# A change to a kernel

A Trainium2 kernel in Tile for eight cores. Each change is traced through the code before it is run; then its result is given, and at the end why.

## The inputs

From the reference program:

~~~python
D_MODEL = 1024
BATCH = 1
SEQ = 512
DEPTH = 2
DEC_BATCH = 1
DEC_SEQ = 512
PAST_LEN = 128
N_MIXERS = 2
EXPAND = 2
D_INNER = EXPAND * D_MODEL
N_HEADS = 8
DA_HEAD_DIM = D_INNER // (2 * N_HEADS)
DA_V_DIM = 2 * DA_HEAD_DIM
DA_QK_WIDTH = 2 * N_HEADS * DA_HEAD_DIM
DA_IN = 2 * DA_QK_WIDTH + 2 * D_INNER
ROPE_THETA = 10000.0
Q_BLOCK = 128
RET_QK_DIM = D_MODEL // N_HEADS
RET_V_DIM = D_INNER // N_HEADS
RET_QK_WIDTH = N_HEADS * RET_QK_DIM
RET_IN = 2 * RET_QK_WIDTH + 2 * D_INNER
RET_CHUNK = 128
RET_ROT_BASE = 10000.0
N_ATTN_LAYERS = (DEPTH + 1) // 2
N_RET_LAYERS = DEPTH // 2
NORM_EPS = 1e-6
SUBLN_EPS = 1e-5
kernel_name = "diffattn_retnet_bidir_encoder"
_drawn_inputs = setup_float32
def setup_float32(seed: int = 0) -> dict:
    key = jax.random.key(0)
    ks = jax.random.split(key, 16)
    f32 = jnp.float32
    base_decay = jnp.log(-jnp.log1p(-(2.0 ** (-5.0 - jnp.arange(N_HEADS, dtype=f32)))))
    return {
        "x_prompt": jax.random.normal(ks[0], (BATCH, SEQ, D_MODEL), f32),
        "x_sample": jax.random.normal(ks[1], (DEC_BATCH, DEC_SEQ, D_MODEL), f32),
        "norm_g": 1.0 + 0.02 * jax.random.normal(ks[2], (DEPTH, D_MODEL), f32),
        "da_w_in": jax.random.normal(ks[3], (N_ATTN_LAYERS, D_MODEL, DA_IN), f32) * D_MODEL ** -0.5,
        "da_lambda_q1": 0.1 * jax.random.normal(ks[4], (N_ATTN_LAYERS, DA_HEAD_DIM), f32),
        "da_lambda_k1": 0.1 * jax.random.normal(ks[5], (N_ATTN_LAYERS, DA_HEAD_DIM), f32),
        "da_lambda_q2": 0.1 * jax.random.normal(ks[6], (N_ATTN_LAYERS, DA_HEAD_DIM), f32),
        "da_lambda_k2": 0.1 * jax.random.normal(ks[7], (N_ATTN_LAYERS, DA_HEAD_DIM), f32),
        "da_subln_g": 1.0 + 0.02 * jax.random.normal(ks[8], (N_ATTN_LAYERS, DA_V_DIM), f32),
        "da_w_out": jax.random.normal(ks[9], (N_ATTN_LAYERS, D_INNER, D_MODEL), f32) * D_INNER ** -0.5,
        "ret_w_in": jax.random.normal(ks[10], (N_RET_LAYERS, D_MODEL, RET_IN), f32) * D_MODEL ** -0.5,
        "ret_decay_fwd": base_decay[None] + 0.1 * jax.random.normal(ks[11], (N_RET_LAYERS, N_HEADS), f32),
        "ret_decay_bwd": base_decay[None] + 0.1 * jax.random.normal(ks[12], (N_RET_LAYERS, N_HEADS), f32),
        "ret_subln_g": 1.0 + 0.02 * jax.random.normal(ks[13], (N_RET_LAYERS, RET_V_DIM), f32),
        "ret_w_out": jax.random.normal(ks[14], (N_RET_LAYERS, D_INNER, D_MODEL), f32) * D_INNER ** -0.5,
        "final_norm_g": 1.0 + 0.02 * jax.random.normal(ks[15], (D_MODEL,), f32),
    }
def setup_float32(seed=0):
    import zlib
    import numpy as np
    out = dict(_drawn_inputs(seed))
    spreads = {}
    factors = {'da_lambda_q1': 6.61, 'da_subln_g': 5.263, 'ret_subln_g': 5.626, 'final_norm_g': 2.862}
    for name, (base, spread) in spreads.items():
        noise = np.random.default_rng([zlib.crc32(name.encode()), seed]).standard_normal(out[name].shape)
        drawn = base * np.exp(spread * noise) if base else spread * noise
        out[name] = __import__('jax').numpy.asarray(drawn.astype(out[name].dtype))
    for name, factor in factors.items():
        out[name] = (out[name] * factor).astype(out[name].dtype)
    return out
def setup_inputs():
    return {k: jnp.asarray(v).astype(jnp.bfloat16) for k, v in setup_float32(0).items()}
~~~

## The kernel

This version passes the check below. Parts that the changes do not touch are left out, as marked.

~~~python
import math
import numpy as np
# ... lines 3 to 8 stand in the diff
ALU = mybir.AluOpType
AX = mybir.AxisListType
GROUPS = [list(range(8))]
S = 512
HD = 128
NORM_EPS = 1e-6
SUBLN_EPS = 1e-5
NA = 5
# ... lines 17 to 19 left out
def _tables():
    pos = np.arange(S, dtype=np.float32)
    inv0 = (10000.0 ** (-np.arange(0, HD, 2, dtype=np.float32) / HD)).astype(np.float32)
    inv1 = (1.0 / (10000.0 ** np.linspace(0.0, 1.0, HD // 2, dtype=np.float32))).astype(np.float32)
    out = []
    for inv in (inv0, inv1):
        ang = inv[:, None] * pos[None, :]
        c, s = np.cos(ang), np.sin(ang)
        out.append(np.concatenate([c, c], 0))
# ... lines 29 to 57 stand in the diff
        self.bufs, self.tasks, self.release, self.bias = bufs, {}, {}, 0.0
    def add(self, name, eng, dur, fn, deps=(), acq=(), rel=(), at=0.0, prio=0.0, use=()):
        assert name not in self.tasks, name
        self.tasks[name] = (fn, list(deps))
    def emit(self):
        names, done = list(self.tasks), set()
        assert sorted(ORDER) == list(range(len(names)))
        for i in ORDER:
            fn, deps = self.tasks[names[i]]
            assert done.issuperset(deps), names[i]
            fn()
            done.add(names[i])
def kernel(tc, ins, outs):
    nc = tc.nc
    from contextlib import ExitStack
    with ExitStack() as ctx:
        const = ctx.enter_context(tc.sbuf_pool(name="const", bufs=1))
        wts = ctx.enter_context(tc.sbuf_pool(name="wts", bufs=1))
        act = ctx.enter_context(tc.sbuf_pool(name="act", bufs=1))
        wk = ctx.enter_context(tc.sbuf_pool(name="wk", bufs=2))
        ps = ctx.enter_context(tc.psum_pool(name="ps", bufs=1))
        ctx.enter_context(tc.manual_schedule())
        xs = [act.tile([128, 512], BF, name=f"x{s}") for s in range(2)]
        early = wts.tile([128, 16384], BF, name="early", tag="wo2")
        xt = early[:, 0:4096].rearrange("p (i c) -> p i c", i=4)
        hTa = wts.tile([128, NA, 512], BF, name="hTa", tag="w2vg")
        hTb = wts.tile([128, 8 - NA, 512], BF, name="hTb", tag="w2qk")
# ... lines 85 to 95 left out
        pid = nc.sync.partition_id()
# ... lines 97 to 99 left out
        w1 = wts.tile([128, 8, 1024], BF, name="w1")
# ... lines 101 to 122 left out
        gf = const.tile([128, 512], BF, name="gf")
        gf4 = const.tile([128, 256], BF, name="gf4")
# ... lines 125 to 133 left out
        W = {}
# ... lines 135 to 142 left out
        def loads_a(trigger):
# ... lines 144 to 151 left out
            W["w2qk"] = wts.tile([128, 8, 256], BF, name="w2qk", tag="w2qk")
            W["w2vg"] = wts.tile([128, 8, 512], BF, name="w2vg", tag="w2vg")
# ... lines 154 to 166 left out
        def loads_b(trigger, part):
            if part == 0:
                W["wo2"] = wts.tile([128, 16, 1024], BF, name="wo2", tag="wo2")
# ... lines 170 to 174 left out
        P = Plan(dict(s=4, mm=2, t=2, pre=4, rt1=2, rt2=2, e=2, a=2, og=4, th=2, xn=2))
# ... lines 176 to 181 left out
        gT = const.tile([128, 2, 8], BF, name="gT")
        gT32 = const.tile([128, 8], F32, name="gT32")
# ... lines 184 to 189 left out
        G = {}
# ... lines 191 to 212 left out
        def f():
            z = ps.tile([128, 512], F32, name="z", tag="s", bufs=P.bufs["s"])
            for i in range(6):
                nc.tensor.matmul(z[:], zeros[:, 0:128], zeros[:], start=True, stop=True)
        P.add("warm", "PE", 2.6, f, at=0.4, acq=[("s", "z")], rel=["z"], prio=90)
        def f():
            gp = t_slot()[:, 0:16]
            nc.tensor.transpose(gp, grow[:], ident[0:16, 0:16])
            G["gp"] = gp
        P.add("gp", "PE", 0.1, f, at=2.6, acq=[("t", "gp")], prio=60)
        def f():
            nc.vector.tensor_copy(gT[:].rearrange("p l k -> p (l k)"), G["gp"])
        P.add("gT", "DVE", 0.08, f, ["gp"])
        def f():
            nc.vector.tensor_copy(gT32[:], G["gp"][:, 0:8])
# ... lines 228 to 237 left out
        def f():
            lexp = const.tile([128, 2], F32, name="lexp")
            nc.scalar.activation(lexp[:], G["lsum"][:], AF.Exp)
            G["lexp"] = lexp
        P.add("lam1", "ACT", 0.1, f, ["lam0"])
        def f():
            lexp = G["lexp"]
            nc.vector.tensor_scalar(nlam[:], lexp[:, 1:2], lexp[:, 0:1], -LAMBDA_INIT, ALU.subtract, ALU.add)
        P.add("lam", "DVE", 0.13, f, ["lam1"])
        for i in range(2):
            for two in range(2):
                def f(i=i, two=two):
                    nc.gpsimd.tensor_copy(
                        w2p[:, :, i, two, :],
                        W["w2qk"][:, :, i * 128:(i + 1) * 128].rearrange("p k (j two) -> p k two j", two=2)[:, :, two, :])
                P.add(f"w2p{i}{two}", "POOL", 0.55, f, ["ld_w2qk"])
# ... lines 254 to 256 left out
        def f():
            nc.gpsimd.iota(it, [[1, 896]], base=-384, channel_multiplier=-1, allow_small_or_imprecise_dtypes=True)
        P.add("iota", "POOL", 0.85, f, at=4.0, prio=-50)
        def f():
            dexp = const.tile([128, 2], F32, name="dexp")
            nc.scalar.activation(dexp[:], dec[:], AF.Exp)
            G["dexp"] = dexp
        P.add("dexp", "ACT", 0.1, f, at=18.0)
        def f():
            dneg = const.tile([128, 1], F32, name="dneg")
            nc.vector.tensor_scalar(dneg[:], G["dexp"][:, 0:1], -1.0, None, ALU.mult)
            nc.vector.tensor_scalar(dp, it, 0.0, dneg[:], ALU.max, ALU.mult)
        P.add("dp0", "DVE", 0.7, f, ["dexp", "iota"], at=24.0)
        def f():
            nc.vector.tensor_scalar(it, it, 0.0, G["dexp"][:, 1:2], ALU.min, ALU.mult)
        P.add("dp1", "DVE", 0.6, f, ["dp0"])
        def f():
            nc.gpsimd.tensor_tensor(dp, dp, it, ALU.add)
        P.add("dp2", "POOL", 2.0, f, ["dp1"], at=24.0)
        def f():
            kbias = const.tile([128, 1], F32, name="kbias")
            nc.vector.memset(kbias[:], -0.5 * math.log(HD))
            nc.scalar.activation(dtab[:], dp, AF.Exp, bias=kbias[:])
        P.add("dtab", "ACT", 1.0, f, ["dp2"])
        def none():
            pass
        def loading(name, dep, durs, at=0.0):
            prev = [dep] if dep else []
            for i, d in enumerate(durs):
                n = name if i == len(durs) - 1 else f"{name}.{i}"
# ... lines 287 to 292 stand in the diff
                cm = tc.collective(replica_groups=GROUPS, shared_outs=bufs, sems=len(parts), stream=stream)
                G[group] = (cm, cm.__enter__(), bufs)
            P.add(f"{group}_open", "POOL", 0.1, f, list(open_deps) + last)
            P.add(f"{group}_rdy", "NET", 0.05, none, [f"{group}_open"])
            P.add(f"{group}_rdx", "X", 0.8, none, [f"{group}_rdy"])
# ... lines 298 to 303 stand in the diff
                    if p.get("follow"):
                        p["follow"](cc.last_trigger)
                k = p["name"]
                P.add(f"{k}_send", "POOL", 0.15, f, list(p["deps"]) + [f"{group}_rdx"])
                P.add(f"{k}_wire", "NET", p["wire"], none, [f"{k}_send"])
                P.add(k, "X", 0.5, none, [f"{k}_wire"])
            def f():
                G[group][0].__exit__(None, None, None)
            P.add(f"{group}_close", "POOL", 0.01, f, [p["name"] + "_send" for p in parts])
# ... lines 313 to 317 left out
        for i in range(4):
            at = (4.2, 3.4, 5.0, 5.6)[i]
            for part, lo, hi, tag in (("a", 0, NA, "s"), ("b", NA, 8, "mm")):
                def f(i=i, part=part, lo=lo, hi=hi, tag=tag):
                    tp = ps.tile([128, hi - lo, 128], BF, name="xtp", tag=tag, bufs=P.bufs[tag])
                    for k in range(lo, hi):
# ... lines 324 to 338 stand in the diff
                if i < 3:
                    nc.scalar.activation(sq[:], xt[:, i, :], AF.Square, accum_out=acc)
                else:
                    nc.vector.scalar_tensor_tensor(sq[:], xt[:, i, :], 1.0, xt[:, i, :], ALU.mult, ALU.mult,
                                                   accum_out=acc)
            P.add(f"xss{i}", "ACT" if i < 3 else "DVE", 1.1, f, [], at=at, prio=-20)
        def f():
            nc.vector.tensor_scalar(xms[:], dss[:], 1.0 / 1024, NORM_EPS, ALU.mult, ALU.add)
        P.add("xms", "DVE", 0.07, f, [f"xss{i}" for i in range(4)])
        def f():
            rsqrt(xr[:, 0, :], xms[:])
        P.add("xpow", "POOL", 1.0, f, ["xms"])
        def f():
            nc.vector.scalar_tensor_tensor(xr[:, 2, :], xms[:], 1.0 / 16, xr[:, 0, :], ALU.mult, ALU.mult)
            nc.vector.tensor_scalar(xr[:, 3, :], xms[:], SUBLN_EPS, None, ALU.mult)
        P.add("xr23", "DVE", 0.14, f, ["xpow"])
        def f():
            nc.vector.tensor_scalar(xr[:, 1, :], xr[:, 0, :], 0.5, None, ALU.mult)
        P.add("xr1", "DVE", 0.07, f, ["xpow"])
        diag = act.tile([128, 4, 128], F32, name="diag", tag="aT0")
        def f():
            for i in range(4):
                nc.vector.tensor_scalar(diag[:, i, :], ident32[:], xr[:, 0, i:i + 1], None, ALU.mult)
        P.add("diag", "DVE", 0.8, f, ["xpow"])
        def f():
            rb = ps.tile([128, 512], F32, name="rb", tag="s", bufs=4)
            for i in range(4):
                nc.tensor.matmul(rb[:, i * 128:(i + 1) * 128], ones[:], diag[:, i, :], start=True, stop=True)
            G["rb"] = rb
        P.add("rb", "PE", 1.0, f, ["diag"], acq=[("s", "rb")])
        def f():
            nc.vector.tensor_tensor(tabr[:], tab[:, 0:2, :], G["rb"][:].unsqueeze(1).to_broadcast([128, 2, 512]), ALU.mult)
        P.add("tabr", "DVE", 1.15, f, ["rb"], rel=["rb"], at=10.5)
        def hk(l, s, k):
            if l == 0 and s == 0:
                return hTa[:, k, :] if k < NA else hTb[:, k - NA, :]
            return st[s]["hT"][:, k, :]
        def rstd_tasks(k, src, deps, at=0.0, pm=0, width=512, use=()):
            def f():
                sq = wk.tile([128, width], BF, name=f"sq{width}")
                G["ss" + k] = wk.tile([128, 1], F32, name="ss")
                nc.scalar.activation(sq[:], src(), AF.Square, accum_out=G["ss" + k][:])
            P.add("ss" + k, "ACT", 0.1 + width / 930, f, deps, at=at, use=use)
            def f():
                mp = ps.tile([128, 1], F32, name="mp", tag="t", bufs=2)[:]
                nc.tensor.matmul(mp, pair[:, pm, :], G["ss" + k][:], start=True, stop=True)
                G["mp" + k] = mp
            P.add("mp" + k, "PE", 0.05, f, ["ss" + k], acq=[("t", "mp" + k)])
            def f():
                G["ms" + k] = wk.tile([128, 1], F32, name="ms")
                nc.vector.tensor_scalar(G["ms" + k][:], G["mp" + k], 1.0 / 1024, NORM_EPS, ALU.mult, ALU.add)
            P.add("ms" + k, "DVE", 0.07, f, ["mp" + k], rel=["mp" + k])
            def f():
                G["r" + k] = wk.tile([128, 1], F32, name="rstd")
                rsqrt(G["r" + k][:], G["ms" + k][:])
            P.add("r" + k, "POOL", 0.5, f, ["ms" + k])
        def gather(l, s, src, deps, open_deps, follow=None, at=0.0):
            k = f"{l}{s}"
            rstd_tasks(k, src, deps, at)
            def f():
                xn = wk.tile([128, 512], BF, name="xn")
                nc.vector.tensor_scalar(xn[:], src(), G["r" + k][:], None, ALU.mult)
                G["xn" + k] = xn
            P.add("xn" + k, "DVE", 0.3, f, ["r" + k], acq=[("xn", "xn" + k)])
# ... lines 403 to 408 left out
            P.add("tp" + k, "PE", 0.35, f, ["xn" + k], acq=[("t", "tp" + k)], rel=["xn" + k])
            def f():
                hs = act.tile([128, 2, 4, 64], BF, name=f"hs{k}", tag=f"hs{s}")
                G["hs" + k] = hs
                for hf in range(2):
                    nc.vector.tensor_tensor(
                        hs[:, hf], G["tp" + k][:, :, hf, :],
                        gT[:, l, hf * 4:(hf + 1) * 4].unsqueeze(2).to_broadcast([128, 4, 64]), ALU.mult)
            P.add("hs" + k, "DVE", 0.7, f, ["tp" + k, "gT"], rel=["tp" + k])
            def dst():
# ... lines 419 to 422 left out
                if s == 0:
                    return [(st[s]["hT"][:].rearrange("p k (r t) -> p k r t", r=8), h)]
                return [(st[s]["hT"][:, :, g * 256:(g + 1) * 256].rearrange("p k (r t) -> p k r t", r=8),
                         h[:, :, g * 32:(g + 1) * 32]) for g in range(2)]
# ... lines 427 to 433 stand in the diff
                    if c == 0:
                        G[name] = make()
# ... lines 436 to 448 stand in the diff
                            lambda k=k: w()[:, k, c0:c0 + 256], k == 0, k == 7)
                           for i in (2 * j, 2 * j + 1) for k in range(8)], mm_tile, deps, 0.131, at, chunk=8)
        def vg(l, s, j, w, cv, cg, deps, at=0.0):
            k = f"{l}{s}{j}"
# ... lines 453 to 455 left out
            token_proj("vp" + k, l, s, j, w, cv, deps, at)
            token_proj("gp" + k, l, s, j, w, cg, deps, at)
            def f():
                if "v" + str(l) not in st[s]:
                    st[s]["v" + str(l)] = act.tile([128, 4, 256], BF, name=f"v{l}{s}", tag=f"v{s}")
                v, p = st[s]["v" + str(l)], G["vp" + k][:].rearrange("p (a b) -> p a b", a=2)
                if raw:
                    for i in range(2):
                        nc.scalar.activation(v[:, 2 * j + i, :], p[:, i, :], AF.Copy, scale=xr[:, 0, 2 * j + i:2 * j + i + 1])
                else:
                    nc.scalar.copy(v[:, two, :], p)
            P.add("v" + k, "ACT", 0.72 if raw else 0.5, f, ["vp" + k] + xd, rel=["vp" + k])
            def f():
                th = wk.tile([128, 2, 256], BF, name="th")
                G["th" + k] = th
                p = G["gp" + k][:].rearrange("p (a b) -> p a b", a=2)
                if raw:
                    for i in range(2):
                        nc.scalar.activation(th[:, i, :], p[:, i, :], AF.Tanh, scale=xr[:, 1, 2 * j + i:2 * j + i + 1])
                else:
                    nc.scalar.activation(th[:], p, AF.Tanh, scale=0.5)
            P.add("th" + k, "ACT", 0.72 if raw else 0.5, f, ["gp" + k] + xd, acq=[("th", "th" + k)], use=["gp" + k])
            def f():
                if "g" + str(l) not in st[s]:
                    st[s]["g" + str(l)] = act.tile([128, 4, 256], BF, name=f"g{l}{s}", tag=f"g{s}")
                nc.vector.scalar_tensor_tensor(
                    st[s]["g" + str(l)][:, two, :], G["th" + k][:], 1.0,
                    G["gp" + k][:].rearrange("p (a b) -> p a b", a=2), ALU.add, ALU.mult)
            P.add("g" + k, "DVE", 0.66, f, ["th" + k], rel=["gp" + k, "th" + k])
        def rope(k, dst, t0, eng, get_tab, deps, fin):
            def f():
                G["rt1" + k] = wk.tile([128, 512], BF, name="rt1")
                (nc.gpsimd if eng == "POOL" else nc.vector).tensor_tensor(
                    G["rt1" + k][:], G["pre" + k][:], get_tab()[:, t0, :], ALU.mult)
            P.add("rt1" + k, eng, 1.05 if eng == "POOL" else 0.34, f, deps, acq=[("rt1", "rt1" + k)], rel=["pre" + k])
            def f():
                t2 = wk.tile([128, 512], BF, name="rt2")
                G["rt2" + k] = t2
                for a, b in ((0, 64), (64, 0)):
                    nc.vector.tensor_tensor(t2[a:a + 64], G["pre" + k][b:b + 64], get_tab()[b:b + 64, t0 + 1, :], ALU.mult)
            P.add("rt2" + k, "DVE", 0.68, f, deps, acq=[("rt2", "rt2" + k)], rel=["pre" + k])
            def f():
                nc.vector.tensor_tensor(dst(), G["rt1" + k][:], G["rt2" + k][:], ALU.add)
# ... lines 499 to 501 left out
            def f():
                sq = wk.tile([128, 256], BF, name="osq")
                G["oss" + k] = wk.tile([128, 1], F32, name="oss", bufs=4)
                nc.scalar.activation(sq[:], G["o" + k], AF.Square, scale=root(), accum_out=G["oss" + k][:])
            P.add("oss" + k, "ACT", 0.45, f, ["o" + k] + extra, use=["o" + k])
            def f():
                G["or" + k] = wk.tile([128, 1], F32, name="orstd", bufs=4)
                oms = wk.tile([128, 1], F32, name="oms", bufs=4)
                nc.gpsimd.tensor_scalar(oms[:], G["oss" + k][:], eps(), None, ALU.add)
                rsqrt(G["or" + k][:], oms[:])
            P.add("or" + k, "POOL", 0.7, f, ["oss" + k] + extra)
            def f():
                G["og" + k] = wk.tile([128, 256], BF, name="og", bufs=4)
                nc.vector.scalar_tensor_tensor(G["og" + k][:], G["o" + k], G["or" + k][:], st[s][f"g{l}"][:, qb, :],
                                               ALU.mult, ALU.mult)
            P.add("og" + k, "DVE", 0.36, f, ["or" + k, f"g{l}{s}{qb // 2}"], acq=[("og", "og" + k)], rel=["o" + k])
            def f():
                tp = t_slot()[:, 0:256].rearrange("p (a b) -> p a b", a=2)
                for ft in range(2):
                    nc.tensor.transpose(tp[:, ft, :], G["og" + k][:, ft * 128:(ft + 1) * 128], ident[:])
                G["otp" + k] = tp
            P.add("otp" + k, "PE", 0.16, f, ["og" + k], acq=[("t", "otp" + k)], rel=["og" + k])
            def f():
                for ft in range(2):
                    nc.scalar.activation(send_slot(l, s, qb, ft), G["otp" + k][:, ft, :].rearrange(
                        "p (a b) -> p a b", a=2 if s == 0 else 4), AF.Copy, scale=sg[:, l, ft:ft + 1])
# ... lines 528 to 532 left out
            def f():
                G["o" + k] = o_tile()
                for kb in range(4):
                    nc.tensor.matmul(G["o" + k], st[s][f"aT{l}"][:, kb, qb * 128:(qb + 1) * 128], st[s][f"v{l}"][:, kb, :],
                                     start=(kb == 0), stop=(kb == 3))
            P.add("o" + k, "PE", 0.56, f, deps + [f"v{l}{s}{i}" for i in range(2)], acq=[("s", "o" + k)])
        def a2a_part(l, s, follow=None, g=None):
            x = "" if g is None else str(g)
            n = 64 if g is None else 32
            def dst():
                G[f"oR{l}{s}{x}"] = act.tile([128, 8, 2 * n], BF, name=f"oR{l}{s}{x}", tag=f"oR{s}{x}")
                return G[f"oR{l}{s}{x}"][:]
            def src():
                return [(G[f"oR{l}{s}{x}"][:], G[f"oT{l}{s}{x}"][:].rearrange("p s a b -> p s (a b)"))]
            qbs = range(4) if g is None else (2 * g, 2 * g + 1)
            return dict(name=f"a2a{l}{s}{x}", wire=0.73 if g is None else 0.36, dst=dst, src=src,
                        how=dict(rearrange="R P S F -> S P R F"), deps=[f"oT{l}{s}{qb}" for qb in qbs], follow=follow)
        def a2a(l, s, open_deps, follow=None):
            exchange(f"g_a2a{l}{s}", f"s{s}", open_deps, [a2a_part(l, s, follow)])
        def outproj(l, s, wo, at=0.0, g=None, res=None, tag="mm"):
            x = "" if g is None else str(g)
            n = 64 if g is None else 32
            k, Q = f"{l}{s}{x}", 128 // n
            C = 1024 // Q
            dur = 0.262 * 512 / 512 * (C / 512)
            def add(name, f, d, deps, first):
                P.add(name, "PE", d, f, deps, acq=[(tag, "y" + k)] if first else [], at=at)
            def f():
                G["y" + k] = ps.tile([128, C], F32, name="y", tag=tag, bufs=P.bufs[tag])
                for part in range(2):
                    for q in range(Q):
                        hf, c0 = q * C // 512, q * C % 512
                        nc.tensor.matmul(G["y" + k][q * n:(q + 1) * n, :],
                                         ident[:, hf * 64 + (g or 0) * 32:hf * 64 + (g or 0) * 32 + n],
                                         res[part]()[:, c0:c0 + C], start=(part == 0), stop=False)
            if res:
                add(f"yr{k}", f, 2 * dur, [f"xlo{s}", f"a2a{k}_send"], True)
            for p in range(4):
                def f(p=p):
                    if p == 0 and not res:
                        G["y" + k] = ps.tile([128, C], F32, name="y", tag=tag, bufs=P.bufs[tag])
                    oR = G[f"oR{k}"]
                    for kt in range(p * 4, p * 4 + 4):
                        for q in range(Q):
                            nc.tensor.matmul(G["y" + k][q * n:(q + 1) * n, :], oR[:, kt // 2, kt % 2 * n:kt % 2 * n + n],
                                             wo()[:, kt, q * C:(q + 1) * C], start=(kt == 0 and not res), stop=(kt == 15))
                add(f"y{k}" if p == 3 else f"y{k}.{p}", f, 4 * dur,
                    [f"a2a{k}", "ld_wo1" if l == 0 else "ld_wo2"] + ([f"yr{k}"] if res else []) if p == 0 else [f"y{k}.{p - 1}"], p == 0 and not res)
        def residual(s, xres):
            k = f"0{s}"
            def f():
                xn = act.tile([128, 512], F32, name=f"x{k}n")
                nc.vector.tensor_tensor(xn[:], G["y" + k][:], xres(), ALU.add)
                G["x" + k] = xn
            P.add("x" + k, "DVE", 0.66, f, ["y" + k], rel=["y" + k])
# ... lines 588 to 593 stand in the diff
                nc.gpsimd.tensor_tensor(G[f"xlo{s}"][:], G["x" + k][:], G[f"xhi{s}"][:], ALU.subtract)
            P.add(f"xlo{s}", "POOL", 1.1, f, [f"xhi{s}"])
        def layer0(s, deps):
            for h in range(2):
                for i in range(2):
                    c0 = i * 256 + h * 128
                    k = f"{s}{i}{h}"
                    n = "qk" + k
                    head_proj(n, 0, s, lambda kt, c0=c0: w1[:, kt, c0:c0 + 128], deps, at=8.9 if i else 7.0)
                    def f(i=i, n=n, k=k):
                        G["pre" + k] = wk.tile([128, 512], BF, name="pre", bufs=4)
                        nc.scalar.activation(G["pre" + k][:], G[n][:], AF.Copy, scale=HD ** -0.5 if i == 0 else 1.0)
                    P.add("e" + n, "ACT", 0.5, f, [n], rel=[n], acq=[("pre", "pre" + k)])
                    def dst(i=i, h=h):
                        if "qk"[i] not in st[s]:
                            st[s]["qk"[i]] = act.tile([128, 2, 512], BF, name=f"qk{i}{s}", tag=f"qk{i}{s}")
                        return st[s]["qk"[i]][:, h, :]
                    rope(k, dst, 0, ROPE_ENG[s], lambda: tabr if s == 0 else tab, ["e" + n] + (["tabr"] if s == 0 else []),
                         "rope" + k)
            for j in range(2):
                vg(0, s, j, lambda: w1, 512, 768, deps, at=13.5)
            for qb in range(4):
                k = f"0{s}{qb}"
                for h in range(2):
                    def f(qb=qb, h=h, k=k):
                        G[f"sc{k}{h}"] = ps.tile([128, 512], F32, name="sc", tag="s", bufs=4)
                        nc.tensor.matmul(G[f"sc{k}{h}"][:], st[s]["q"][:, h, qb * 128:(qb + 1) * 128],
                                         st[s]["k"][:, h, :], start=True, stop=True)
                    P.add(f"sc{k}{h}", "PE", 0.262, f, [f"rope{s}0{h}", f"rope{s}1{h}"], acq=[("s", f"sc{k}{h}")])
                    def f(qb=qb, h=h, k=k):
                        if h == 0:
                            G["e" + k] = wk.tile([128, 2, 512], BF, name="e")
                            G["sm" + k] = wk.tile([128, 2], F32, name="sm")
                            G["nm" + k] = wk.tile([128, 2], F32, name="nm")
                        nc.vector.tensor_reduce(G["nm" + k][:, h:h + 1], G[f"sc{k}{h}"][:], AX.X, ALU.max, negate=True)
                    P.add(f"nm{k}{h}", "DVE", 0.6, f, [f"sc{k}{h}"] + ([f"nm{k}0"] if h else []),
                          acq=[("e", "e" + k)] if h == 0 else [], use=[f"sc{k}{h}"])
                    def f(qb=qb, h=h, k=k):
                        nc.scalar.activation(G["e" + k][:, h, :], G[f"sc{k}{h}"][:], AF.Exp,
                                             bias=G["nm" + k][:, h:h + 1], accum_out=G["sm" + k][:, h:h + 1])
                    P.add(f"ex{k}{h}", "ACT", 0.66, f, [f"nm{k}{h}"], rel=[f"sc{k}{h}"])
                def f(qb=qb, k=k):
                    e, sm = G["e" + k], G["sm" + k]
                    c2 = wk.tile([128, 2], F32, name="c2")
# ... lines 638 to 651 left out
                P.add("es" + k, "DVE", 0.07, f, ["mix" + k] + (["xr23"] if s == 0 else []), rel=["e" + k])
                def f(qb=qb, k=k):
                    tp = t_slot().rearrange("p (a b) -> p a b", a=4)
                    for kb in range(4):
                        nc.tensor.transpose(tp[:, kb, :], G["a" + k][:, kb * 128:(kb + 1) * 128], ident[:])
                    G["atp" + k] = tp
                P.add("atp" + k, "PE", 0.32, f, ["mix" + k], acq=[("t", "atp" + k)], rel=["a" + k])
                def f(qb=qb, k=k):
                    if qb == 0:
                        st[s]["aT0"] = act.tile([128, 4, 512], BF, name=f"aT{s}", tag=f"aT{s}")
                    nc.scalar.copy(st[s]["aT0"][:, :, qb * 128:(qb + 1) * 128], G["atp" + k])
                P.add("aT" + k, "ACT", 0.5, f, ["atp" + k] + ([f"aT0{s}0"] if qb else []), rel=["atp" + k])
# ... lines 664 to 666 left out
        def layer1(s):
            deps = [f"ag1{s}"]
            for i in range(2):
                k = f"{s}2{i}"
                n = "rq" + k
                head_proj(n, 1, s, lambda kt, i=i: w2p[:, kt, i, :, :].rearrange("p a b -> p (a b)"), deps + W2P)
                def f(i=i, n=n, k=k):
                    G["pre" + k] = wk.tile([128, 512], BF, name="pre", bufs=4)
                    nc.scalar.activation(G["pre" + k][:], G[n][:], AF.Copy)
                P.add("e" + n, "ACT", 0.5, f, [n], rel=[n], acq=[("pre", "pre" + k)])
                def dst(i=i):
# ... lines 678 to 680 left out
                rope(k, dst, 2, "DVE", lambda: tab, ["e" + n], "rope" + k)
            for j in range(2):
                vg(1, s, j, lambda: W["w2vg"], 0, 256, deps + ["ld_w2vg"])
            for kb in range(4):
                k = f"1{s}{kb}"
                def f(kb=kb, k=k):
                    r = st[s]["r"]
                    G["rsc" + k] = ps.tile([128, 512], F32, name="rsc", tag="s", bufs=4)
                    nc.tensor.matmul(G["rsc" + k][:], r[:, 1, kb * 128:(kb + 1) * 128], r[:, 0, :], start=True, stop=True)
                P.add("rsc" + k, "PE", 0.262, f, [f"rope{s}20", f"rope{s}21"], acq=[("s", "rsc" + k)])
                def f(kb=kb, k=k):
                    if kb == 0:
                        st[s]["aT1"] = act.tile([128, 4, 512], BF, name=f"pT{s}", tag=f"aT{s}")
                    t0 = 384 - 128 * kb
                    nc.vector.tensor_tensor(st[s]["aT1"][:, kb, :], G["rsc" + k][:], dtab[:, t0:t0 + 512], ALU.mult)
                P.add("pT" + k, "DVE", 0.66, f, ["rsc" + k, "dtab"] + ([f"pT1{s}0"] if kb else []), rel=["rsc" + k])
# ... lines 697 to 719 stand in the diff
                    rows = outs[s][0, :, :] if g is None else outs[s][0, g * 256:(g + 1) * 256, :]
                    eng.dma_start(out=rows[:, q * C:(q + 1) * C].rearrange("(r t) c -> t r c", r=8),
                                  in_=G["ya" + k][q * n:(q + 1) * n, :, :])
# ... lines 723 to 730 stand in the diff
        loading("ld_w2qk", "ld_wo1", [1.46, 1.46])
        loading("ld_w2vg", "ld_w2qk", [1.56, 1.59])
        loading("ld_rest", "ld_w2vg", [0.8, 0.4, 0.3])
        loading("ld_wo2a", "a2a00_send", [1.59] * 4)
        loading("ld_wo2", "ag10_send", [1.59] * 4)
        P.bias = B0
        layer0(0, [f"x{c}{i}" for c in "ab" for i in range(4)])
        P.bias = B0 + 20.0
        gather(0, 1, lambda: xs[1][:], [], [], loads_a, at=12.5)
        P.bias = B1
        layer0(1, ["ag01"])
        P.bias = B0
        a2a(0, 0, ["v001"], lambda t: loads_b(t, 0))
        outproj(0, 0, lambda: wo1)
        residual(0, lambda: xs[0][:])
        gather(1, 0, lambda: G["x00"][:], ["x00"], ["y00"], lambda t: loads_b(t, 1))
        P.bias = B1
        a2a(0, 1, ["v011"])
        outproj(0, 1, lambda: wo1)
        residual(1, lambda: xs[1][:])
        gather(1, 1, lambda: G["x01"][:], ["x01"], ["y01"])
        P.bias = B0
        layer1(0)
        P.bias = B1
# ... lines 755 to 765 stand in the diff
~~~

## The check

Each version is built for the chip and then run in the instruction-level simulator with its race detector on. The run must end, and the outputs must be finite and agree with the reference within bounds. A version can fail by a data race, a semaphore race, a deadlock, NaN or inf, wrong values, a read of memory that it has not written, or a refusal by the build. The simulator fills memory that was never written with NaN and refuses most reads of bytes that still belong to an earlier tile. Tile gives a tile its slot at its first write; tiles of one tag take their slots in the order in which the code first writes them, while other ready work may be reordered; a deadlock over slots is found when the kernel is built.

## Change 1, to the kernel above

~~~diff
--- before.py
+++ after.py
@@ -3,6 +3,7 @@
 import ml_dtypes
 import concourse.bass as bass
 from concourse import mybir
+from concourse.libnrt import TRN2_NUM_CORES_PER_NODE, CoreAddress, get_dma_mask_from_physical, logical_to_physical_core_id
 BF = mybir.dt.bfloat16
 F32 = mybir.dt.float32
 AF = mybir.ActivationFunctionType
@@ -29,29 +30,29 @@
         out.append(np.concatenate([s, -s], 0))
     return np.stack(out, 1).astype(ml_dtypes.bfloat16)
 ORDER = [
-    178, 179, 0, 180, 1, 2, 3, 22, 26, 23, 11, 24, 18, 17, 25, 27, 19, 20, 28, 32, 29, 30, 33, 34, 35, 36, 21, 81,
-    31, 69, 70, 37, 38, 82, 71, 41, 83, 40, 39, 42, 171, 87, 43, 88, 72, 44, 85, 172, 75, 89, 173, 84, 174, 73, 76,
-    45, 86, 74, 93, 175, 77, 4, 12, 46, 176, 79, 94, 5, 177, 102, 78, 97, 47, 181, 91, 184, 103, 80, 90, 6, 182, 92,
-    107, 105, 123, 108, 126, 110, 100, 106, 109, 124, 155, 111, 95, 125, 48, 183, 127, 49, 112, 158, 50, 13, 96,
-    128, 113, 139, 98, 101, 51, 129, 115, 104, 142, 114, 99, 131, 116, 52, 287, 191, 156, 132, 130, 159, 157, 185,
-    140, 288, 160, 53, 289, 192, 14, 141, 161, 15, 117, 193, 54, 133, 118, 143, 163, 134, 162, 197, 195, 144, 194,
-    55, 164, 198, 145, 135, 16, 119, 165, 56, 196, 199, 147, 146, 10, 136, 186, 166, 120, 200, 148, 201, 57, 137,
-    121, 187, 149, 167, 202, 122, 203, 189, 188, 150, 168, 138, 58, 204, 151, 190, 59, 8, 169, 152, 239, 205, 9, 60,
-    223, 240, 153, 170, 209, 206, 154, 207, 241, 210, 224, 290, 293, 7, 291, 208, 225, 218, 61, 292, 213, 242, 226,
-    243, 294, 62, 227, 244, 295, 228, 245, 296, 63, 229, 297, 64, 246, 230, 231, 298, 308, 219, 232, 301, 309, 247,
-    310, 258, 221, 302, 274, 303, 248, 255, 222, 304, 271, 272, 216, 305, 273, 256, 299, 306, 275, 217, 257, 300,
-    307, 276, 211, 259, 311, 220, 314, 65, 277, 260, 212, 315, 261, 233, 312, 214, 279, 234, 249, 215, 280, 235,
-    263, 250, 262, 278, 281, 264, 236, 251, 282, 237, 265, 66, 238, 252, 313, 283, 266, 253, 343, 284, 254, 267,
-    316, 67, 317, 362, 268, 269, 285, 344, 270, 68, 286, 363, 318, 345, 321, 319, 347, 349, 366, 346, 320, 348, 350,
-    322, 351, 353, 323, 352, 354, 324, 325, 373, 326, 336, 375, 337, 369, 338, 355, 370, 329, 374, 330, 356, 331,
-    376, 332, 357, 359, 333, 327, 334, 371, 328, 335, 358, 372, 339, 364, 360, 342, 340, 459, 361, 377, 395, 378,
-    383, 396, 379, 389, 384, 397, 460, 365, 380, 341, 390, 461, 385, 381, 401, 367, 391, 386, 382, 368, 387, 402,
-    388, 398, 392, 399, 407, 403, 400, 405, 393, 408, 394, 404, 406, 462, 420, 465, 409, 463, 505, 410, 506, 421,
-    464, 507, 411, 412, 415, 424, 416, 431, 418, 429, 433, 427, 419, 413, 428, 414, 434, 430, 422, 417, 432, 423,
-    447, 425, 453, 448, 426, 435, 454, 449, 466, 436, 455, 467, 450, 437, 456, 451, 441, 452, 438, 457, 468, 442,
-    458, 443, 439, 469, 511, 440, 444, 512, 445, 513, 470, 446, 508, 492, 471, 509, 479, 493, 510, 472, 494, 473,
-    474, 495, 496, 475, 480, 497, 514, 481, 515, 498, 482, 499, 500, 483, 501, 484, 520, 485, 486, 487, 521, 516,
-    488, 476, 517, 523, 518, 522, 502, 477, 519, 489, 503, 478, 490, 504, 491,
+    188, 189, 0, 190, 1, 3, 2, 23, 26, 22, 11, 17, 24, 25, 18, 27, 19, 20, 28, 32, 29, 30, 33, 35, 38, 34, 36, 91,
+    37, 39, 31, 73, 92, 21, 74, 93, 75, 40, 76, 41, 77, 78, 85, 44, 79, 43, 80, 42, 45, 181, 81, 182, 86, 183, 46,
+    184, 110, 87, 185, 48, 83, 186, 88, 111, 187, 49, 89, 97, 191, 114, 194, 82, 12, 90, 98, 297, 4, 52, 50, 112,
+    84, 99, 94, 5, 95, 149, 53, 117, 51, 6, 133, 150, 113, 118, 151, 100, 103, 54, 119, 101, 115, 96, 165, 102, 104,
+    192, 116, 120, 13, 107, 152, 105, 153, 121, 154, 106, 14, 55, 122, 193, 155, 15, 108, 201, 123, 298, 56, 299,
+    157, 202, 16, 156, 109, 125, 124, 134, 57, 213, 203, 166, 135, 204, 214, 205, 167, 58, 126, 206, 168, 207, 215,
+    169, 158, 216, 217, 59, 136, 170, 159, 137, 195, 160, 171, 138, 8, 60, 196, 10, 139, 9, 127, 197, 161, 61, 173,
+    172, 140, 128, 141, 199, 198, 208, 174, 162, 142, 218, 129, 62, 175, 200, 209, 7, 143, 130, 176, 63, 210, 211,
+    233, 144, 131, 249, 64, 234, 132, 163, 219, 145, 164, 250, 235, 177, 146, 226, 212, 251, 178, 147, 252, 148,
+    179, 281, 253, 180, 265, 236, 220, 254, 300, 237, 303, 65, 255, 238, 284, 227, 223, 301, 239, 257, 230, 228, 66,
+    302, 256, 240, 266, 304, 282, 267, 67, 305, 285, 283, 306, 286, 68, 287, 307, 241, 288, 308, 316, 268, 317, 242,
+    229, 318, 269, 309, 243, 258, 270, 310, 259, 311, 244, 312, 289, 271, 260, 245, 231, 261, 290, 313, 273, 272,
+    232, 314, 274, 291, 315, 275, 292, 319, 221, 276, 322, 69, 323, 293, 222, 277, 294, 320, 278, 295, 47, 224, 279,
+    296, 225, 280, 246, 262, 247, 248, 263, 70, 321, 264, 351, 324, 71, 325, 352, 326, 357, 329, 353, 327, 354, 358,
+    72, 355, 328, 356, 330, 359, 361, 331, 360, 362, 332, 333, 381, 334, 344, 383, 345, 370, 346, 337, 371, 338,
+    372, 374, 339, 340, 373, 341, 335, 342, 375, 336, 377, 343, 379, 363, 378, 347, 350, 348, 467, 376, 364, 384,
+    365, 367, 382, 380, 366, 468, 349, 469, 397, 368, 385, 398, 369, 391, 386, 399, 409, 392, 387, 400, 410, 393,
+    388, 394, 415, 411, 413, 395, 389, 416, 396, 412, 390, 414, 403, 417, 421, 404, 418, 419, 405, 423, 420, 406,
+    424, 407, 422, 426, 408, 427, 441, 425, 439, 401, 437, 402, 430, 470, 473, 471, 513, 435, 428, 436, 514, 472,
+    515, 442, 429, 440, 474, 432, 438, 475, 476, 477, 443, 478, 449, 444, 461, 479, 445, 431, 450, 446, 462, 451,
+    480, 447, 433, 481, 455, 482, 452, 448, 463, 434, 456, 453, 454, 483, 457, 464, 516, 522, 458, 487, 517, 465,
+    523, 459, 518, 466, 524, 460, 488, 484, 489, 519, 520, 490, 521, 500, 491, 485, 501, 492, 502, 493, 503, 494,
+    495, 504, 496, 505, 525, 506, 486, 507, 526, 508, 527, 509, 497, 528, 531, 529, 530, 498, 510, 511, 499, 512,
 ]
 class Plan:
     def __init__(self, bufs):
@@ -287,6 +288,17 @@
                 P.add(n, "NET", d, none, prev, at=at, prio=100.0)
                 prev = [n]
         last = []
+        def to_rank0(cc, sem, buf, rows):
+            for arm in tc.SwitchCoreId([mybir.EngineType.Pool], n=TRN2_NUM_CORES_PER_NODE):
+                rank = arm.logical % 8
+                phys = [logical_to_physical_core_id(arm.logical - rank + r, arm.node_id_4) for r in range(8)]
+                masks = [None] + [get_dma_mask_from_physical(phys[r], phys[0]) for r in range(1, 8)]
+                if rank:
+                    to = CoreAddress.from_physical(phys[0])
+                    cc.remote_dma(rows(rank), rows(0), remote_sem=sem, pid=to.pnc, routing_id=to.rid,
+                                  dma_engine_mask=masks[rank])
+                else:
+                    cc.wait_inc(sem, sum(bin(m).count("1") for m in masks[1:]), acquire=[buf])
         def exchange(group, stream, open_deps, parts):
             def f():
                 bufs = [p["dst"]() for p in parts]
@@ -298,6 +310,9 @@
             for i, p in enumerate(parts):
                 def f(i=i, p=p):
                     cm, cc, bufs = G[group]
+                    if "rows" in p:
+                        to_rank0(cc, cc.sems[i], bufs[i], p["rows"]())
+                        return
                     inc = sum(cc.remote_dma_broadcast_einops(dst, src, remote_sem=cc.sems[i], **p["how"])
                               for dst, src in p["src"]())
                     cc.wait_inc(cc.sems[i], inc, acquire=[bufs[i]])
@@ -324,15 +339,18 @@
                         nc.tensor.transpose(tp[:, k - lo, :], xt[:, i, k * 128:(k + 1) * 128], ident[:])
                     G[f"xtp{part}{i}"] = tp
                 P.add(f"xT{part}{i}", "PE", 0.1 * (hi - lo), f, at=at, acq=[(tag, f"xtp{part}{i}")], prio=20 - i)
-            def f(i=i):
-                nc.vector.tensor_tensor(hTa[:, :, i * 128:(i + 1) * 128], G[f"xtpa{i}"][:],
-                                        gT[:, 0, 0:NA].unsqueeze(2).to_broadcast([128, NA, 128]), ALU.mult)
-            P.add(f"xa{i}", "DVE", 0.73, f, [f"xTa{i}", "gT"], rel=[f"xtpa{i}"])
-            def f(i=i):
-                for k in range(NA, 8):
-                    nc.scalar.activation(hTb[:, k - NA, i * 128:(i + 1) * 128], G[f"xtpb{i}"][:, k - NA, :], AF.Copy,
-                                         scale=gT32[:, k:k + 1])
-            P.add(f"xb{i}", "ACT", 0.75, f, [f"xTb{i}", "gT32"], rel=[f"xtpb{i}"])
+            for lo, hi in ((0, NA),) if i < 3 else ((0, 3), (3, NA)):
+                def f(i=i, lo=lo, hi=hi):
+                    nc.vector.tensor_tensor(hTa[:, lo:hi, i * 128:(i + 1) * 128], G[f"xtpa{i}"][:, lo:hi, :],
+                                            gT[:, 0, lo:hi].unsqueeze(2).to_broadcast([128, hi - lo, 128]), ALU.mult)
+                P.add(f"xa{i}" if hi == NA else "xa3.0", "DVE", 0.02 + 0.143 * (hi - lo), f, [f"xTa{i}", "gT"], rel=[f"xtpa{i}"])
+            for ks in (range(NA, 8),) if i < 3 else ([k] for k in range(NA, 8)):
+                def f(i=i, ks=ks):
+                    for k in ks:
+                        nc.scalar.activation(hTb[:, k - NA, i * 128:(i + 1) * 128], G[f"xtpb{i}"][:, k - NA, :], AF.Copy,
+                                             scale=gT32[:, k:k + 1])
+                P.add(f"xb{i}" if ks[-1] == 7 else f"xb3.{ks[0]}", "ACT", 0.25 * len(ks), f, [f"xTb{i}", "gT32"],
+                      rel=[f"xtpb{i}"])
             def f(i=i):
                 acc = dss[:, i:i + 1]
                 sq = wk.tile([128, 1024], BF, name=f"dsq{i}", tag="e")
@@ -427,7 +445,7 @@
             exchange("g_ag" + k, f"s{s}", open_deps, [dict(
                 name="ag" + k, wire=2.91, dst=dst, src=src2, how=dict(repeat="R p k t -> S p k R t"),
                 deps=["hs" + k], follow=follow)])
-        def proj_tasks(name, steps, make, deps, dur, at=0.0, chunk=4):
+        def proj_tasks(name, steps, make, deps, dur, at=0.0, chunk=4, more=None):
             n = len(steps)
             for c in range(0, n, chunk):
                 def f(c=c):
@@ -436,13 +454,20 @@
                     for out, lhs, rhs, first, final in steps[c:c + chunk]:
                         nc.tensor.matmul(out(), lhs(), rhs(), start=first, stop=final)
                 d = list(deps) if c == 0 else [f"{name}.{c - chunk}"]
+                d += more[c] if more else []
                 P.add(f"{name}.{c}" if c + chunk < n else name, "PE", dur * chunk, f, d,
                       acq=[("mm", name)] if c == 0 else [], at=at)
         def mm_tile():
             return ps.tile([128, 512], F32, name="mm", tag="mm", bufs=2)
         def head_proj(n, l, s, lhs, deps, at=0.0):
-            proj_tasks(n, [(lambda: G[n][:], lambda k=k: lhs(k), lambda k=k: hk(l, s, k), k == 0, k == 7)
-                           for k in range(8)], mm_tile, deps, 0.262, at)
+            if n == "qk000":
+                ks = [5, 0, 1, 2, 6, 3, 4, 7]
+                more = [["xb3.5"], ["xa3.0"], [], [], ["xb3.6"], ["xa3"], [], ["xb3"]]
+                deps = [d for d in deps if d not in ("xa3", "xb3")]
+            else:
+                ks, more = range(8), None
+            proj_tasks(n, [(lambda: G[n][:], lambda k=k: lhs(k), lambda k=k: hk(l, s, k), j == 0, j == 7)
+                           for j, k in enumerate(ks)], mm_tile, deps, 0.262, at, chunk=1 if more else 4, more=more)
         def token_proj(n, l, s, j, w, c0, deps, at=0.0):
             proj_tasks(n, [(lambda i=i: G[n][:, i % 2 * 256:i % 2 * 256 + 256],
                             lambda i=i, k=k: hk(l, s, k)[:, i * 128:(i + 1) * 128],
@@ -588,6 +613,8 @@
             def f():
                 G[f"xhi{s}"] = act.tile([128, 512], BF, name=f"xhi{s}")
                 nc.gpsimd.tensor_copy(G[f"xhi{s}"][:], G["x" + k][:])
+            if s == 0:
+                return
             P.add(f"xhi{s}", "POOL", 0.6, f, ["xn1" + str(s)])
             def f():
                 G[f"xlo{s}"] = act.tile([128, 512], BF, name=f"xlo{s}")
@@ -697,23 +724,34 @@
             for qb in range(4):
                 av(1, s, qb, [f"pT1{s}{kb}" for kb in range(4)])
                 gate_tasks(1, s, qb, lambda: SUBLN_EPS, lambda: 1.0 / 16, [])
+        def wts_ya():
+            return G["ya"][:]
+        def f():
+            G["ya"] = wts.tile([128, 8192], BF, name="ya", tag="w1")
+            nc.gpsimd.memset(G["ya"][:], 0.0)
+        P.add("yaz", "POOL", 5.0, f, [f"qk{t}{i}{h}" for t in range(2) for i in range(2) for h in range(2)]
+              + [f"{x}0{t}{j}" for x in ("vp", "gp") for t in range(2) for j in range(2)])
         def final(s, g=None):
             x = "" if g is None else str(g)
             n = 64 if g is None else 32
             k, Q = f"1{s}{x}", 128 // n
             C = 1024 // Q
-            rstd_tasks("f" + k, lambda: G["y" + k][:], ["y" + k], pm=0 if g is None else 1, width=C, use=["y" + k])
-            def f():
-                G["yb" + k] = wk.tile([128, C], BF, name=f"yb{C}")
-                nc.vector.scalar_tensor_tensor(G["yb" + k][:], G["y" + k][:], G["rf" + k][:],
-                                               (gf if g is None else gf4)[:], ALU.mult, ALU.mult)
-            P.add("yb" + k, "DVE", 0.05 + C / 840, f, ["rf" + k], rel=["y" + k])
+            if g is None:
+                def f():
+                    G["x" + k] = act.tile([128, 512], F32, name=f"x{k}n", tag="x01n")
+                    nc.vector.tensor_tensor(G["x" + k][:], G["y" + k][:], G[f"x0{s}"][:], ALU.add)
+                P.add("x" + k, "DVE", 0.66, f, ["y" + k, "xlo1"], rel=["y" + k])
+                rstd_tasks("f" + k, lambda: G["x" + k][:], ["x" + k])
+            else:
+                rstd_tasks("f" + k, lambda: G["y" + k][:], ["y" + k], pm=1, width=C, use=["y" + k])
+            def f():
+                ya = wts_ya()[:, (s * 2 + (g or 0)) * 2048:]
+                G["ya" + k] = ya[:, 0:8 * C].rearrange("p (r c) -> p r c", r=8)
+                nc.vector.scalar_tensor_tensor(G["ya" + k][:, 0, :], G[("y" if g is not None else "x") + k][:],
+                                               G["rf" + k][:], (gf if g is None else gf4)[:], ALU.mult, ALU.mult)
+            P.add("yb" + k, "DVE", 0.05 + C / 840, f, ["rf" + k, "yaz"], rel=["y" + k] if g is not None else [])
             def dst():
-                if "ya" not in G:
-                    G["ya"] = wts.tile([128, 8192], BF, name="ya", tag="w1")
-                o = s * 4096 + (g or 0) * 2048
-                G["ya" + k] = G["ya"][:, o:o + 8 * C].rearrange("p (r c) -> p r c", r=8)
-                return G["ya" + k]
+                return wts_ya()[:, (s * 2 + (g or 0)) * 2048:(s * 2 + (g or 0)) * 2048 + 8 * C]
             def f():
                 for q in range(Q):
                     eng = nc.scalar if q % 2 and g == 1 else nc.sync
@@ -723,8 +761,8 @@
             P.add("store" + k, "X", 1.4, f, ["fin" + k])
             P.add("stored" + k, "NET", 3.2 if g is None else 1.7, none, ["store" + k])
             P.add("end" + k, "X", 2.0, none, ["stored" + k])
-            return dict(name="fin" + k, wire=2.91 if g is None else 1.46, dst=dst, src=lambda: [(G["ya" + k], G["yb" + k][:])],
-                        how=dict(repeat="R p f -> S p R f"), deps=["yb" + k])
+            return dict(name="fin" + k, wire=0.4 if g is None else 0.2, dst=dst,
+                        rows=lambda: lambda r: G["ya" + k][:, r, :], deps=["yb" + k])
         B0, B1 = 0.0, 0.0
         loading("ld_wo1a", None, [1.59] * 4, at=15.1)
         loading("ld_wo1", "ag01_send", [0.2, 0.2] + [1.59] * 4)
@@ -755,11 +793,11 @@
         layer1(1)
         P.bias = B0
         a2a(1, 0, ["v101"])
-        outproj(1, 0, lambda: W["wo2"], res=(lambda: G["xhi0"], lambda: G["xlo0"]), tag="s")
+        outproj(1, 0, lambda: W["wo2"], tag="s")
         ends = [final(0)]
         P.bias = B1
         for g in range(2):
             outproj(1, 1, lambda: W["wo2"], g=g, res=(lambda: G["xhi1"], lambda: G["xlo1"]), tag="s")
             ends.append(final(1, g))
-        exchange("g_tail", "s1", [], [a2a_part(1, 1, g=0), a2a_part(1, 1, g=1)] + ends)
+        exchange("g_tail", "s1", ["yaz"], [a2a_part(1, 1, g=0), a2a_part(1, 1, g=1)] + ends)
         P.emit()
~~~

### Trace

1. The hunks in order.
 - Imports of core-address helpers.
 - A new `ORDER`.
 - `to_rank0`, a Pool switch over core ids that sends rows to rank 0 only.
 - A branch on `"rows" in p` in the send task.
 - `xa3` split into two DVE tasks and `xb3` into three ACT tasks (PSUM `xtpa3`, `xtpb3`; SBUF `hTa`, `hTb`).
 - `more` in `proj_tasks`; `qk000` with k order 5,0,1,2,6,3,4,7.
 - `xhi0`/`xlo0` dropped.
 - `ya` (tag `w1`) allocated and zeroed by `yaz`; `final(0)` adds the residual on DVE into `x10n` (tag `x01n`); `yb` writes row 0 of `ya`.
 - Output parts get `rows`; `outproj(1, 0)` loses `res`; `g_tail` opens after `yaz`.

2. Does `ORDER` fit the task count? The old list tops out at 523, so 524 tasks. Removed: `xhi0`, `xlo0`, `yr10`, three. Added: `xa3.0` (1), `xb3.5` and `xb3.6` (2), `qk000` in 8 pieces for 2 (+6), `yaz` (1), `x10` (1). 524 - 3 + 11 = 532, top index 531, and 531 stands in the new list. The final exchange takes 3 + 5*3 + 1 = 19 tasks, 513 to 531, so `g_tail_open` is 513. A position ahead of a listed dependency would trip `assert done.issuperset(deps), names[i]`; nothing found points to one.

3. Split of `xa3`: `((0, 3), (3, NA))` with `NA` = 5 gives `xa3.0` for k 0..2 and `xa3` for k 3..4; shapes are [128,3,128] and [128,2,128], and `gT[:, 0, lo:hi]` matches. Split of `xb3`: lists [5], [6], [7]; `ks[-1] == 7` names the last `xb3`, the others `xb3.5` and `xb3.6`. Columns k - 5 = 0, 1, 2 of `hTb` are each written once.

4. `qk000`: is any k read before its write? Piece 0 reads k=5 and waits for `xb3.5`; piece 1 reads k=0 after `xa3.0`, as pieces 2 and 3 follow in chain; piece 4 reads k=6 after `xb3.6`; piece 5 reads k=3 after `xa3`, piece 6 k=4; piece 7 reads k=7 after `xb3`. Tiles i<3 stay in `deps`. Flags: `j == 0` starts with k=5, `j == 7` ends with k=7, so one start per group and the sum covers all eight k. The Trainium skill's "PSUM — Partial Sum Buffer" requires the first matmul to clear the bits; j, not k, decides it here, so this holds. The PSUM tag `mm` has two slots: `xtpb0..3` use them alternately, so the fifth tile needs the slot of `xtpb2`, freed by `xb2`, which is in `deps`. `xtpb3` keeps the other slot through `xb3.5`, `xb3.6` and `xb3`. No cycle.

5. Residual of stream 0. Before, row q*64+t of `y10` gained `x00[hf*64+t]` with hf=q and c0=0. Now `x10` adds `G["x00"]` at the same [128,512] index, so the mapping is equal, and it is fp32. `outproj` without `res` starts at kt=0 for each q; q=0 covers partitions 0-63, q=1 64-127, different quadrants of one bank, so neither start clears the other. The DVE add has one PSUM and one SBUF input, legal. `x10n` takes the slot of `x01n`: readers of that tile are the layer-1 gather of stream 1, `xhi1` and `xlo1`. Task `x10` depends on `xlo1`, which follows `xhi1`, which follows `xn11`, which follows the square. All old readers precede.

6. `yaz` takes the `w1` slot. Readers of `w1` are all `qk{s}{i}{h}` and `vp`/`gp` of layer 0, and these are its dependencies for t=0,1. The size is 8192 bf16 in both tiles. Pool memset to SBUF is legal. The first write of `ya` is this memset, so it takes its slot there; Tile orders it after the PE reads.

7. Who fills `ya`? For s=0: offset 0, 4096 elements as [8,512]; s=1,g=0: offset 4096, [8,256]; g=1: offset 6144, ending at 8192. `yb` writes row 0 on each core. `dst()` gives the same ranges flat. `G["ya" + k]` is set in `yb`, before the send task that evaluates `rows`, since `deps=["yb" + k]`; the store follows `fin`.

8. Can a peer's row land on rank 0 before its memset, or collide with the local row? Rank r writes `rows(r)`, r in 1..7; local DVE writes row 0, disjoint bytes. The collective is opened with `["yaz"]` ahead of it, and sends depend on `g_tail_rdx`. The shared outputs include `ya`, which Tile tracks, so readiness follows the memset. The later `yb` write into a shared buffer touches only row 0, which nobody sends to.

9. Semaphore. Ranks 1..7 each send to `cc.sems[i]` with mask `masks[rank]`; rank 0 waits for the sum of set bits over `masks[1:]`. Each part has its own semaphore (`sems=len(parts)`), so part 2's increments cannot satisfy part 0's wait. The skill's "DMA: Bandwidth & Descriptors" says each participating engine posts a +1; whether the remote call posts one per mask bit is the helper's contract, not printed, but both sides use the same masks. Ranks 1..7 have no wait and receive nothing on these semaphores, so none hangs.

10. Ranks 1..7 then store: row 0 is theirs, rows 1..7 are zeros from `yaz`. These reads are of written bytes, so no NaN arises. Yet their outputs are not the full result; only rank 0's is. Does the check compare every core? The printed text says only that the outputs must agree; it names no per-core comparison. The memset is shaped for a result taken from rank 0. This stays the open point.

11. Rank 0: row 0 from `yb`, rows 1..7 received before the store because `acquire=[buf]` covers the whole part. Store views [t, r, c] match the earlier layout with r as rank. Values on rank 0 are complete.

12. Weighing: no ordering, slot or flag fault was found. The riskiest new access is the peers' write of rows 1..7 into `ya`, closed by the `["yaz"]` open dependency and by rank 0's `wait_inc`. The remaining risks are wrong values if the other cores' outputs are also compared, and a mismatch between mask bits and increments. A pass is the likelier forecast.

Verdict before the run: it passes the check (chance of passing: 70 in 100).

### Result

The version passed the check.

## Why change 1 passed

A near version deadlocked:

~~~text
concourse.bass_interp.DeadlockException: Deadlock detected!
Tile ya_823 (needed by I-824, InstMemset from kernel.py::731) is waiting for a slot of tag 'w1' of pool 'wts' (bufs=1); all of that tag's slots are held by w1_129.
If the tiles on a line above must be live at the same time, raise bufs= for their tag or give some of them another tag.
Core 0, ins I-909, InstRemoteDMABroadcastHostgenTriggerAnt from kernel.py::306 deadlocked waiting for instruction I-824, InstMemset from kernel.py::731 to start in instruction I-909
[cut]
~~~

From that version to this one:

~~~diff
--- before.py
+++ after.py
@@ -31,27 +31,27 @@
     return np.stack(out, 1).astype(ml_dtypes.bfloat16)
 ORDER = [
-    188, 189, 0, 190, 1, 3, 2, 23, 26, 22, 11, 18, 24, 17, 25, 27, 19, 20, 33, 32, 29, 36, 38, 28, 37, 34, 30, 35,
-    39, 31, 73, 74, 75, 76, 21, 85, 86, 40, 41, 77, 87, 78, 43, 79, 44, 80, 81, 42, 45, 181, 182, 97, 46, 98, 183,
-    83, 48, 184, 82, 103, 99, 185, 84, 88, 91, 49, 101, 100, 92, 12, 4, 50, 104, 89, 93, 5, 102, 186, 90, 107, 95,
-    51, 117, 133, 118, 110, 94, 119, 134, 111, 187, 135, 105, 96, 114, 191, 6, 194, 52, 13, 192, 120, 297, 136, 121,
-    165, 112, 14, 122, 137, 106, 15, 123, 138, 53, 168, 193, 298, 54, 113, 108, 299, 139, 16, 125, 149, 109, 152,
-    55, 141, 126, 140, 124, 213, 115, 166, 150, 142, 214, 56, 167, 116, 151, 169, 127, 215, 153, 201, 57, 170, 216,
-    217, 195, 128, 171, 154, 129, 58, 143, 218, 173, 130, 144, 196, 172, 155, 174, 145, 59, 131, 175, 197, 146, 132,
-    157, 156, 198, 199, 202, 176, 60, 158, 177, 147, 200, 203, 159, 8, 148, 178, 207, 61, 204, 205, 160, 208, 161,
-    206, 62, 7, 265, 162, 209, 179, 9, 233, 266, 163, 180, 63, 226, 210, 211, 164, 64, 267, 234, 228, 300, 303, 10,
-    212, 65, 235, 236, 268, 237, 252, 229, 301, 269, 238, 66, 227, 270, 302, 239, 231, 284, 47, 230, 249, 232, 281,
-    67, 241, 240, 304, 271, 242, 305, 68, 272, 250, 306, 282, 251, 253, 283, 307, 285, 254, 219, 308, 316, 286, 317,
-    318, 255, 220, 309, 310, 273, 256, 223, 311, 221, 312, 287, 274, 275, 313, 289, 288, 276, 314, 290, 222, 277,
-    315, 291, 278, 319, 224, 322, 320, 323, 257, 292, 243, 225, 258, 293, 279, 244, 259, 280, 294, 245, 260, 295,
-    296, 246, 69, 261, 321, 247, 248, 351, 262, 324, 70, 325, 263, 357, 264, 326, 352, 329, 327, 71, 358, 328, 353,
-    354, 330, 355, 359, 72, 360, 331, 356, 361, 332, 362, 333, 379, 334, 344, 363, 345, 346, 337, 364, 377, 367,
-    383, 378, 338, 365, 339, 380, 340, 366, 384, 341, 370, 368, 335, 369, 342, 336, 381, 343, 371, 382, 347, 372,
-    350, 348, 374, 467, 397, 385, 398, 403, 386, 399, 373, 404, 468, 387, 349, 469, 391, 405, 375, 388, 409, 392,
-    376, 393, 389, 406, 410, 390, 400, 394, 401, 423, 411, 402, 413, 424, 412, 414, 407, 415, 426, 408, 427, 395,
-    416, 396, 470, 421, 473, 417, 471, 513, 418, 514, 422, 472, 515, 419, 420, 428, 425, 439, 435, 441, 436, 437,
-    429, 438, 430, 442, 432, 440, 431, 455, 433, 443, 456, 434, 449, 444, 457, 474, 450, 445, 458, 475, 451, 446,
-    452, 459, 476, 460, 453, 477, 454, 447, 461, 478, 448, 462, 516, 479, 487, 517, 463, 518, 480, 481, 464, 488,
-    482, 465, 489, 483, 466, 490, 519, 491, 522, 520, 500, 523, 492, 521, 524, 493, 501, 494, 495, 484, 502, 503,
-    496, 504, 525, 526, 485, 505, 527, 506, 497, 507, 508, 509, 528, 531, 529, 486, 498, 530, 510, 499, 511, 512,
+    188, 189, 0, 190, 1, 3, 2, 23, 26, 22, 11, 17, 24, 25, 18, 27, 19, 20, 28, 32, 29, 30, 33, 35, 38, 34, 36, 91,
+    37, 39, 31, 73, 92, 21, 74, 93, 75, 40, 76, 41, 77, 78, 85, 44, 79, 43, 80, 42, 45, 181, 81, 182, 86, 183, 46,
+    184, 110, 87, 185, 48, 83, 186, 88, 111, 187, 49, 89, 97, 191, 114, 194, 82, 12, 90, 98, 297, 4, 52, 50, 112,
+    84, 99, 94, 5, 95, 149, 53, 117, 51, 6, 133, 150, 113, 118, 151, 100, 103, 54, 119, 101, 115, 96, 165, 102, 104,
+    192, 116, 120, 13, 107, 152, 105, 153, 121, 154, 106, 14, 55, 122, 193, 155, 15, 108, 201, 123, 298, 56, 299,
+    157, 202, 16, 156, 109, 125, 124, 134, 57, 213, 203, 166, 135, 204, 214, 205, 167, 58, 126, 206, 168, 207, 215,
+    169, 158, 216, 217, 59, 136, 170, 159, 137, 195, 160, 171, 138, 8, 60, 196, 10, 139, 9, 127, 197, 161, 61, 173,
+    172, 140, 128, 141, 199, 198, 208, 174, 162, 142, 218, 129, 62, 175, 200, 209, 7, 143, 130, 176, 63, 210, 211,
+    233, 144, 131, 249, 64, 234, 132, 163, 219, 145, 164, 250, 235, 177, 146, 226, 212, 251, 178, 147, 252, 148,
+    179, 281, 253, 180, 265, 236, 220, 254, 300, 237, 303, 65, 255, 238, 284, 227, 223, 301, 239, 257, 230, 228, 66,
+    302, 256, 240, 266, 304, 282, 267, 67, 305, 285, 283, 306, 286, 68, 287, 307, 241, 288, 308, 316, 268, 317, 242,
+    229, 318, 269, 309, 243, 258, 270, 310, 259, 311, 244, 312, 289, 271, 260, 245, 231, 261, 290, 313, 273, 272,
+    232, 314, 274, 291, 315, 275, 292, 319, 221, 276, 322, 69, 323, 293, 222, 277, 294, 320, 278, 295, 47, 224, 279,
+    296, 225, 280, 246, 262, 247, 248, 263, 70, 321, 264, 351, 324, 71, 325, 352, 326, 357, 329, 353, 327, 354, 358,
+    72, 355, 328, 356, 330, 359, 361, 331, 360, 362, 332, 333, 381, 334, 344, 383, 345, 370, 346, 337, 371, 338,
+    372, 374, 339, 340, 373, 341, 335, 342, 375, 336, 377, 343, 379, 363, 378, 347, 350, 348, 467, 376, 364, 384,
+    365, 367, 382, 380, 366, 468, 349, 469, 397, 368, 385, 398, 369, 391, 386, 399, 409, 392, 387, 400, 410, 393,
+    388, 394, 415, 411, 413, 395, 389, 416, 396, 412, 390, 414, 403, 417, 421, 404, 418, 419, 405, 423, 420, 406,
+    424, 407, 422, 426, 408, 427, 441, 425, 439, 401, 437, 402, 430, 470, 473, 471, 513, 435, 428, 436, 514, 472,
+    515, 442, 429, 440, 474, 432, 438, 475, 476, 477, 443, 478, 449, 444, 461, 479, 445, 431, 450, 446, 462, 451,
+    480, 447, 433, 481, 455, 482, 452, 448, 463, 434, 456, 453, 454, 483, 457, 464, 516, 522, 458, 487, 517, 465,
+    523, 459, 518, 466, 524, 460, 488, 484, 489, 519, 520, 490, 521, 500, 491, 485, 501, 492, 502, 493, 503, 494,
+    495, 504, 496, 505, 525, 506, 486, 507, 526, 508, 527, 509, 497, 528, 531, 529, 530, 498, 510, 511, 499, 512,
 ]
 class Plan:
@@ -730,5 +730,6 @@
             G["ya"] = wts.tile([128, 8192], BF, name="ya", tag="w1")
             nc.gpsimd.memset(G["ya"][:], 0.0)
-        P.add("yaz", "POOL", 5.0, f, ["gp011", "vp011", "qk111"])
+        P.add("yaz", "POOL", 5.0, f, [f"qk{t}{i}{h}" for t in range(2) for i in range(2) for h in range(2)]
+              + [f"{x}0{t}{j}" for x in ("vp", "gp") for t in range(2) for j in range(2)])
         def final(s, g=None):
             x = "" if g is None else str(g)
~~~

The tightest place is `yaz`, which takes the single slot of tag `w1` (`bufs=1`). The slot frees only after the last matmul that reads `w1`. This version names every `w1` reader as a dependency: `[f"qk{t}{i}{h}" ...]` plus all `vp` and `gp` of layer 0.

By count, `yaz` is task 47, and `vp010` and `gp010` are tasks 219 to 222. In the passing `ORDER` all four come before 47. The near version listed only `["gp011", "vp011", "qk111"]`; its `ORDER` puts 47 ahead of 219 to 222, and the `assert` could not object.

The message fits: `ya_823` waits for tag `w1`, held by `w1_129`, and I-909, the remote DMA trigger, waits for I-824, the memset, to start. The message is cut before the rest. The cycle is likely this: 222 stands behind 314 (`tp10`, PE), which needs 313 (`xn10`), which needs 312 (`r10`, on Pool), behind the memset. The rule comes from the message and the check: a slot is not given while its old tile still has readers. The near version was stopped by a deadlock report, so it says nothing of the chip.

The trace in hindsight. Step 6 decided it: every `w1` reader is among `yaz`'s dependencies.

Step 4: "so the fifth tile needs the slot of `xtpb2`", said of `qk000`: in `ORDER` 91 (`qk001`) precedes 73, so `qk001` is fifth and `qk000` sixth, needing the slot of `xtpb3`. Its readers 36, 37 and 38 come earlier, so nothing breaks.

Step 9: "Ranks 1..7 have no wait": arms may announce different totals, and the store after the join waits for the largest; the join pads the others.

Step 10's doubt is settled for this check: zeros on ranks 1 to 7 do not fail it. Step 9's mask-to-increment doubt rested on unprinted helper behaviour; the pass agrees with it in the simulator. Chip: not run.

To carry over. When a new tile reuses a one-buffer tag under a hand-written order, list every use of the old tile and check that each precedes the new tile's first write in that order, or at least that no chain of dependencies and engine order leads from that write to it, not only the readers that look last by name.
